# A change to a kernel

A Trainium2 kernel in raw Bass. Each change is traced through the code before it is run; then its result is given, and at the end why.

## The inputs

From the reference program:

~~~python
D_MODEL = 1024
BATCH = 1
SEQ = 256
DEPTH = 1
HEAD_DIM = 64
N_Q_HEADS = 8
N_KV_HEADS = 2
WINDOW = 128
ATT_BLOCK = 128
N_BUCKETS = 32
MAX_DISTANCE = 128
REC_HEADS = 4
REC_KEY_DIM = 128
REC_VAL_DIM = 128
REC_CHUNK = 64
D_FF = 2816
PLE_DIM = 256
EPS = 1e-6
ATT_Q_W = N_Q_HEADS * HEAD_DIM
ATT_KV_W = N_KV_HEADS * HEAD_DIM
REC_K_W = REC_HEADS * REC_KEY_DIM
REC_V_W = REC_HEADS * REC_VAL_DIM
IN_W = ATT_Q_W + 2 * ATT_KV_W + 2 * REC_K_W + 2 * REC_V_W + 2 * D_MODEL
DEPTH_2 = 2
SB_HEADS = 8
SB_HEAD_DIM = 64
SB_WIDTH = SB_HEADS * SB_HEAD_DIM
RW_HEADS = 8
RW_HEAD_DIM = 64
RW_WIDTH = RW_HEADS * RW_HEAD_DIM
RW_DECAY_LORA = 64
RW_AAA_LORA = 64
RW_GATE_LORA = 160
RW_GN_EPS = 64e-5
RW_IN = 3 * RW_WIDTH + RW_DECAY_LORA + RW_AAA_LORA + RW_GATE_LORA
HYB_IN = 3 * SB_WIDTH + RW_IN
HYB_OUT = SB_WIDTH + RW_WIDTH
MLA_HEADS = 16
MLA_NOPE = 64
MLA_ROPE = 32
MLA_V = 64
MLA_Q_RANK = 384
MLA_KV_RANK = 256
MLA_DOWN = MLA_Q_RANK + MLA_KV_RANK + MLA_ROPE
def setup_inputs(seed=0):
    out = dict(first_inputs(seed))
    for name, value in second_inputs(seed + 1).items():
        if name != "x":
            out[name + "_2"] = value
    return out
def setup_inputs(seed=0):
    import zlib
    import numpy as np
    out = dict(_drawn_inputs(seed))
    spreads = {}
    factors = {'rec_norm': 3.056,
     'norm_ple': 5.269,
     'ffn_conv_b_2': 8.0,
     'ple_gate_norm_2': 5.81,
     'rw_w2_2': 3.13,
     'rw_a0_2': 4.102,
     'rw_k_k_2': 4.266,
     'rw_k_a_2': 3.017,
     'rw_ln_w_2': 3.019,
     'rw_ln_b_2': 8.0,
     'mla_q_norm_2': 8.0,
     'mla_kv_norm_2': 5.951}
    for name, (base, spread) in spreads.items():
        noise = np.random.default_rng([zlib.crc32(name.encode()), seed]).standard_normal(out[name].shape)
        drawn = base * np.exp(spread * noise) if base else spread * noise
        out[name] = __import__('jax').numpy.asarray(drawn.astype(out[name].dtype))
    for name, factor in factors.items():
        out[name] = (out[name] * factor).astype(out[name].dtype)
    return out
~~~

## The kernel

This version passes the check below. Parts that the changes do not touch are left out, as marked.

~~~python
from contextlib import ExitStack
import numpy as np
import concourse.bass as bass
from concourse import mybir
F32 = mybir.dt.float32
F32R = mybir.dt.float32r
I32 = mybir.dt.int32
U8 = mybir.dt.uint8
ALU = mybir.AluOpType
ACT = mybir.ActivationFunctionType
AX = mybir.AxisListType
P = 128
SEQ = 256
TT = SEQ // P
D = 1024
KD = D // P
F = 2816
KF = F // P
GROUPS = KF // 2
BAY = 2048
BAYS = 6
# ... lines 22 to 25 left out
class Signal:
    def __init__(self, ctx, nc, name, book, new):
        self.sem = ctx.enter_context(nc.semaphore(name))
        self.name, self.book, self.new, self.count = name, book, new, 0
    def inc(self, *event, by=1):
        self.count += by
        assert (self.name, event) not in self.new, (self.name, event)
        self.new[self.name, event] = self.count
        return self.sem, by
    def at(self, *event):
        if self.book:
            return self.sem, self.book[self.name, event]
        return self.sem, 1
# ... lines 39 to 44 left out
    def at_group(self, i, f, g, *event):
        if not self.book:
            return self.sem, 1
        first = g if g < 4 or g == GROUPS - 1 else 2 + g % 2
# ... lines 49 to 111 left out
    places, at = {}, 0
# ... lines 113 to 128 left out
def lay_out(x):
# ... lines 130 to 140 left out
    for name, at in vector_places().items():
        v = names[name].reshape(-1, min(P, names[name].size))
        cols[0:v.shape[1], at:at + v.shape[0]] = v.T
    hyb, down = x["hyb_w_in_2"][0], x["mla_w_down_2"][0]
# ... lines 145 to 155 left out
    for n, (key, _) in enumerate(MIX_COLUMNS):
        if key[0] == "ri":
            out["mix_in"][n] = evens_first(out["mix_in"][n], 256).reshape(P, -1)
    for n, (key, _) in enumerate(HYB_COLUMNS):
# ... lines 160 to 170 left out
N_CONSTS = 4
# ... lines 172 to 176 left out
def in_halves(t):
    return t.rearrange("p (a b) -> p b a" if len(t.shape) == 2 else "p k (a b) -> p k b a", a=2)
def two_halves(t):
    return t.rearrange("p (a b) -> p a b" if len(t.shape) == 2 else "p k (a b) -> p k a b", a=2)
def back_in_order(t):
    return t.rearrange("p (b a) -> p a b" if len(t.shape) == 2 else "p k (b a) -> p k a b", a=2)
def build(nc, I, scratch, out, book):
    new = {}
    ctx = ExitStack()
    with ctx:
# ... lines 187 to 190 left out
        bay = sb("weight_bays", [P, BAYS, BAY])
        bay_lo = nc.alloc_sbuf_tensor_at("weights_second_parts", [P, BAYS, BAY], F32R, offset=nc.sbuf_base - 4 * BAYS * BAY)
        h = sb("h", [P, KD, SEQ])
        sq = sb("squares", [P, KD, SEQ])
        mixer_lo = nc.alloc_sbuf_tensor_at("mixer_x_second_part", [P, KD, SEQ], F32R, offset=nc.sbuf_base - 4 * KD * SEQ)
        xT = sb("xT", [P, KD, SEQ])
        mixer_hi = nc.alloc_sbuf_tensor_at("mixer_x_first_part", [P, KD, SEQ], F32R, offset=nc.sbuf_base - 4 * KD * SEQ)
        emb = sb("embedding", [P, KD, SEQ])
# ... lines 199 to 208 left out
        pT = sb("pT", [P, 3, 2, SEQ])
# ... lines 210 to 215 left out
        def carve_split(at, name, *shape):
            end = at + int(np.prod(shape))
            assert end <= ARENA, end
            return nc.alloc_sbuf_tensor_at(name, [P, *shape], F32R, offset=arena_byte + 4 * at), end
# ... lines 220 to 227 left out
        hidT, at = carve(0, 2, 2, SEQ)
        gatev, at = carve(at, 2, 2, SEQ)
        gluT, at = carve(at, 2, 2, SEQ)
        glu2, at = carve(at, 2, 2, SEQ)
# ... lines 232 to 239 left out
        ps = ctx.enter_context(nc.psum_tensor("ps", [P, 8, 512], F32))
        column = vector_places()
        def col(name, j=0):
            if name == "norm_ffn1":
                return first_gains[:, j:j + 1]
            return cols[:, column[name] + j:column[name] + j + 1]
        chunks, plan = {}, []
        def chunk(key, view, rows=slice(0, P)):
# ... lines 248 to 254 left out
        def ffn_chunks(f):
            first = len(chunks)
# ... lines 257 to 261 left out
        for n, (key, _) in enumerate(MIX_COLUMNS):
# ... lines 263 to 270 left out
        for key in (("wk", 0), ("wk", 1), ("wr", 0), ("wr", 1), "lora_in"):
            flat_chunk(key, hyb_in[key])
        flat_chunk("lora_in_tail", I["lora_in_tail"][0])
        for key in (("wv", 0), ("wv", 1), ("sq", 0)):
# ... lines 275 to 277 left out
        for key in (("sq", 1), ("sk", 0), ("sk", 1), ("sv", 0), ("sv", 1)):
# ... lines 279 to 299 left out
        consts_in = signal("constants_in")
# ... lines 301 to 308 left out
        h_ready = signal("h_ready")
# ... lines 310 to 319 left out
        emb_p = signal("embedding_projected")
        emb_a = signal("embedding_kept")
# ... lines 322 to 326 left out
        second_halves, _ = carve(8192, 2, 2, SEQ)
# ... lines 328 to 335 left out
        w_hi_ready = signal("weights_first_part_ready")
        w_lo_d = signal("weights_second_part_by_vector")
# ... lines 338 to 345 left out
        rqT, at = carve(0, RH, SEQ)
        kT, at = carve(at, RH, SEQ)
        fT, at = carve(at, RH, SEQ)
        bT, at = carve(at, RH, SEQ)
        vR, at = carve(at, TT, 512)
        zT, at = carve(at, 2, RH, SEQ)
        orec, _ = carve(at - 2 * RH * SEQ, TT, 512)
        osq, _ = carve(at - RH * SEQ, TT, 512)
        AT, at = carve(at, 3, RH, P)
        sgT, at = carve(at, RH, SEQ)
        akT, at = carve(at, 2, SEQ)
        gT, at = carve(at, 16, SEQ)
        att_hi, at = carve_split(at, "attended_first_part", 4, SEQ)
        rec_hi, at = carve_split(at, "recurrent_first_part", 4, SEQ)
        att_lo, _ = carve_split(at, "attended_second_part", 4, SEQ)
        aqT, at = carve(at, 4, SEQ)
        av, at = carve(at, TT, P)
        sc, at = carve(at, AH, 384)
        pbT, at = carve(at, 4, 384)
        assert at <= ARENA - 2 * BAY
        vT = pbT[:, 0, 0:SEQ]
        bias, at = carve(22528, AH, 384)
        late_hi, _ = carve_split(ARENA - 2 * BAY, "gate_weights_first_parts", 2, BAY)
        mT, _ = carve(0, KD, SEQ)
        rec_lo, _ = carve_split(19712, "recurrent_second_part", 4, SEQ)
        rows_hi = {("att_proj", 0): late_hi[:, 0], ("att_proj", 1): late_hi[:, 1],
                   ("rec_proj", 0): carve_split(2048, "rec_proj_first_parts_0", BAY)[0][:], ("rec_proj", 1): carve_split(17664, "rec_proj_first_parts_1", BAY)[0][:],
                   ("mix_out", 0): late_hi[:, 0], ("mix_out", 1): late_hi[:, 1],
                   ("mix_out", 2): carve_split(4096, "mix_out_first_parts_2", BAY)[0][:], ("mix_out", 3): carve_split(6144, "mix_out_first_parts_3", BAY)[0][:]}
# ... lines 375 to 380 stand in the diff
        den = sb("softmax_sum", [P, AH, 2])
        esink = sb("sink_exp", [P, AH, 2])
        sinkb = sb("sinks", [P, AH])
        lbc = sb("lower_bound", [P, RH])
# ... lines 385 to 410 left out
        pgate, _ = carve(0, KD, SEQ)
        sqg, _ = carve(4096, KD, SEQ)
        outb, _ = carve(4096, TT, D)
# ... lines 414 to 429 left out
        G, _ = carve(0, 2, 8, 4, P)
        pfT, at = carve(0, 15, SEQ + 1)
# ... lines 432 to 435 left out
        dm0, at = carve(at, RWT, SEQ)
        aT, at = carve(at, RWT, SEQ)
        kk, at = carve(at, RWT, SEQ)
        ktmp, at = carve(at, RWT, SEQ)
        at = max(at, 8192)
        xm, at = carve(at, 15, SEQ)
        obT = xm[:, 0:4]
        bonus = xm[:, 4:8]
        AR, at = carve(at, RWT, 2, 2, P)
        Bk, at_k = carve(at, RWT, SEQ)
        Kk, at_k = carve(at_k, RWT, SEQ)
        M1, _ = carve(at, 4, 4, HALF)
        at = at_k
        at += 16 * P
        YX, at = carve(at, 4, 4, P)
        rs, _ = carve(at - 2048 - 2048, 8, 64)
        us, _ = carve(at - 2048 - 2048 + 512, 8, 64)
        s0, _ = carve(14080, RWT, 2, 64)
        yv, _ = carve(at - 2048 - 2048 + 1024, 2, 8, 64)
        qaT, at = carve(at, 4, SEQ)
        kaT, at = carve(at, 4, SEQ)
        va, at = carve(at, TT, 512)
        lsp, at = carve(at, 2, 2, 384)
        wst, at = carve(at, 2, 2, 384)
        ysq, _ = carve(at - 3072, 2, 8, 64)
        oa_hi, oa_lo = mixer_hi[:, 0:4], mixer_hi[:, 4:8]
        ob_hi, _ = carve_split(20480, "recurrent_outputs_first_part", 4, SEQ)
        ob_lo, _ = carve_split(21504, "recurrent_outputs_second_part", 4, SEQ)
# ... lines 464 to 472 left out
        row_heads, _ = carve(12544, RWT, P)
        heads_in = signal("row_heads_in")
        key_rows, _ = carve(13056, SEQ)
# ... lines 476 to 498 left out
        hyb_hi, _ = carve_split(16128, "hybrid_weights_first_parts", 2, BAY)
        hyb_hi0, _ = carve_split(23296, "first_hybrid_weights_first_parts", BAY)
        esq0, _ = carve(20224, KD, SEQ)
# ... lines 502 to 518 left out
        cl_hi, at = carve_split(0, "latent_first_part", 5, SEQ)
        cl_lo, at = carve_split(at, "latent_second_part", 5, SEQ)
        qtok, at = carve(at, TT, MH, QH)
        ktok2, at = carve(at, TT, MH, QH)
        assert at <= 10240
        qkT, at = carve(10240, 3, 2, SEQ)
        msc, at = carve(at, 6, 384)
        mpb, at = carve(at, 4, 384)
        assert at <= 16384
        vtk, at = carve(16384, TT, MH, 64)
        rt, at = carve(at, 4, TT * MH * 16)
        mo_hi, at = carve_split(at, "mla_output_first_part", KD, SEQ)
        mlsq, at = carve(at, 5, SEQ)
        esq, at = carve(at, KD, SEQ)
        krT, at = carve(at, SEQ)
        krot, at = carve(at, TT, 32)
        down_hi, _ = carve_split(4096, "downward_weights_first_parts", 2, BAY)
# ... lines 536 to 544 left out
        def mla_o_views(n):
            raw = bay[:, chunks["mla_o", n] % BAYS]
# ... lines 547 to 602 left out
        def bay_view(key, offset, shape):
            b = bay[:, chunks[key] % BAYS, offset:offset + int(np.prod(shape))]
            return b.rearrange("p (a b) -> p a b", a=shape[0]) if len(shape) == 2 else b
# ... lines 606 to 609 left out
        def used_up_to(key, i=None):
            n = chunks[key] + 1
            return used.sem, n if i is None else i * BAYS + n
        def wait_weights(eng, key, i=None):
            c = chunks[key]
            count = 16 * (c // BAYS + 1)
            eng.wait_ge(landed[c % BAYS].sem, count if i is None else i * 16 + count)
# ... lines 617 to 629 left out
        def split_views(f, kind, g):
            c = ffn_chunk(kind, g)
            raw = bay[:, chunks[f, c] % BAYS]
# ... lines 633 to 644 left out
        def _(sp):
# ... lines 646 to 649 left out
                sp.dma_start(pT[:], I["pT"]).then_inc(consts_in.sem, 16)
# ... lines 651 to 661 left out
            for kind, key, *rest in plan:
# ... lines 663 to 668 left out
                def group_load(n, i=None):
# ... lines 670 to 672 left out
                    else:
                        first = (kind == "up") * GROUPS + g
# ... lines 675 to 699 left out
        def _(pe):
            def weights(key, i=None):
                c = chunks[key]
                count = 16 * (c // BAYS + 1)
                pe.wait_ge(landed[c % BAYS].sem, count if i is None else i * 16 + count)
# ... lines 705 to 739 left out
            def add_squares_behind(stage, q):
                n = key_after(stage)
                if n == "mla" and q < PAIRS - 1:
# ... lines 743 to 745 left out
                if n == "hyb":
# ... lines 747 to 753 left out
                for c in range(factors):
                    for t in range(TT):
                        mm = nc.tensor.matmul(ps[:, b, c * SEQ + t * P:c * SEQ + (t + 1) * P], ones[:, 0:P], diag[:, 2 * c + t], start=True, stop=True)
                mm.then_inc(*spread_p.inc(n))
# ... lines 758 to 770 stand in the diff
                    through(mm, key)
            def embedding_kept(eng, stage, q):
                eng.wait_ge(*emb_a.at(stage, q))
            by_halves = (in_halves(x_hi[:]), in_halves(x_lo[:]))
# ... lines 775 to 789 left out
            def half_features(f, kind, half, dst, hi, lo):
                ks = range(4 * half, 4 * half + 4)
                event = ("half",) if half == 0 else ()
                pe.wait_ge(*w_hi_ready.at(f, 0, kind, 0, *event))
# ... lines 794 to 803 left out
                pe.wait_ge(*w_lo_d.at(f, 0, kind, 0, *event))
# ... lines 805 to 824 left out
            def ffn(f):
                def into_hidden(g, i=None):
# ... lines 827 to 835 left out
                    if g == 0:
                        wait_split(pe, (w_hi_ready, w_lo_d), f, "gate", 0)
                        through(first_features(f, [ps[:, 4 + j, 0:SEQ] for j in range(2)], *parts["gate"], False), gate)
                        wait_split(pe, (w_hi_ready,), f, "up", 0)
                        split_features(ps[:, 4, SEQ:2 * SEQ], *parts["up"], 0, wait_rests=lambda: wait_split(pe, (w_lo_d,), f, "up", 0))
# ... lines 841 to 843 left out
                    for n, key in enumerate((gate, up)):
                        kind = ("gate", "up")[n]
                        wait_split(pe, (w_hi_ready,), f, kind, g, i)
# ... lines 847 to 916 left out
            def wait_mix(m, rests=True):
                pe.wait_ge(*w_hi_ready.at(MIX_CHUNKS[m]))
# ... lines 919 to 921 left out
            def wait_rests(key):
                pe.wait_ge(*w_lo_d.at(key))
# ... lines 924 to 942 left out
            def wait_hyb(m):
                pe.wait_ge(*w_hi_ready.at(HYB_CHUNKS[m]))
# ... lines 945 to 961 left out
            def project_features(name, first, second, b0, bank_free=None):
                for n in range(2):
                    hi, lo = (t.rearrange("p (a b) -> p a b", a=2) for t in rows_views((name, n))[1:])
                    pe.wait_ge(*w_hi_ready.at(name, n))
                    pe.wait_ge(*w_lo_d.at(name, n))
                    for tile in range(KD):
                        if bank_free and n == 0 and tile % 2 == 0:
                            pe.wait_ge(*bank_free(tile // 2))
                        dst = ps[:, b0 + tile // 2, tile % 2 * SEQ:(tile % 2 + 1) * SEQ]
                        for m, (w, x) in enumerate(((hi, first), (lo, first), (hi, second))):
                            for j in range(2):
                                mm = nc.tensor.matmul(dst, w[:, j, tile * P:(tile + 1) * P], in_halves(x[:, 2 * n + j]), start=(n + j + m + tile % 2 == 0),
# ... lines 974 to 977 left out
            def whole_x(n):
                for q in range(PAIRS):
                    pe.wait_ge(*x_d.at(n, q))
            def mix1():
# ... lines 982 to 990 stand in the diff
                mix_features(3, 3)
                for n in range(2):
                    pe.wait_ge(*proj_a.at("rf", n))
                    mix_tokens(4 + n, n)
# ... lines 995 to 1109 left out
                            mm.then_inc(*acc_ready.inc("mix1", tile // 2))
# ... lines 1111 to 1145 left out
            def hyb():
# ... lines 1147 to 1396 left out
                for n in range(4):
                    hi, lo = (t.rearrange("p (a b) -> p a b", a=2) for t in hyb_out_views(n)[1:])
                    first, second, at = (oa_hi, oa_lo, 2 * n) if n < 2 else (ob_hi, ob_lo, 2 * n - 4)
# ... lines 1400 to 1415 left out
                            mm.then_inc(*acc_ready.inc("hyb", tile // 2))
# ... lines 1417 to 1441 left out
                        mm.then_inc(*acc_ready.inc("mla", tile // 2))
                if tiles[-1] == KD - 1:
                    through(mm, ("mla_o", n))
            def mla():
# ... lines 1446 to 1607 left out
        def _(act):
# ... lines 1609 to 1637 left out
            def split_weights(f, g, i=None, which=slice(0, None)):
                for kind, of in split_steps(g)[which]:
                    raw, hi, _ = split_views(f, kind, of)
                    c = ffn_chunk(kind, of)
                    wait_weights(act, (f, c), i)
                    if c >= HI_BAYS:
                        act.wait_ge(*used_up_to((f, c - HI_BAYS), i))
                    nc.scalar.activation(hi, raw, ACT.Copy).then_inc(*w_hi_ready.inc(f, g, kind, of - g))
                    if g >= 2 and kind == "up":
                        split_hidden(f, g - 1, i, g, "before")
            def keep_second_halves(f, g, i, kind):
                n = int(kind == "up")
                act.wait_ge(*used_up_to((f, ffn_chunk(kind, g)), i))
                nc.scalar.activation(two_halves(second_halves[:, n]), back_in_order(ps[:, 4 + 2 * n:6 + 2 * n, SEQ:2 * SEQ]), ACT.Copy).then_inc(*second_half_kept.inc(f, g, kind))
# ... lines 1652 to 1683 left out
            def keep(dst, b, key, *event, func=ACT.Copy):
                act.wait_ge(*used_up_to(key))
# ... lines 1686 to 1700 left out
            def prep(m):
                raw, hi, _ = mix_views(m)
                wait_weights(act, MIX_CHUNKS[m])
                if m < 3:
                    act.wait_ge(*used_up_to(("ffn1", 3 * GROUPS - 3 + m)))
                elif m < len(MIX_SLOT):
                    act.wait_ge(*used_up_to(MIX_CHUNKS[m - (3 if m < 12 else 2)]))
                elif m < len(MIX_SLOT) + 2:
                    act.wait_ge(*att_d.at("biased", AH - 1))
                else:
                    act.wait_ge(*used_up_to(MIX_CHUNKS[m - 2]))
                nc.scalar.activation(hi, raw, ACT.Copy).then_inc(*w_hi_ready.inc(MIX_CHUNKS[m]))
# ... lines 1713 to 1718 stand in the diff
                embedding("ple1", 4, pairs=(2, 3))
                lower_bound()
                for n in range(2):
                    prep(2 + n)
# ... lines 1723 to 1761 left out
                def first_parts_of_rows(*key):
                    raw, hi, _ = rows_views(key)
                    wait_weights(act, key)
                    nc.scalar.activation(hi, raw, ACT.Copy).then_inc(*w_hi_ready.inc(*key))
                act.wait_ge(*used_up_to(MIX_CHUNKS[-1]))
# ... lines 1767 to 1770 left out
                for t in range(TT):
# ... lines 1772 to 1774 left out
                    nc.scalar.activation(osq[:, t], ps[:, 6 + t], ACT.Square).then_inc(*rec_a.inc("squares", t))
# ... lines 1776 to 1782 left out
                for n in range(2):
                    act.wait_ge(*used_up_to(("att_proj", n)))
                    first_parts_of_rows("mix_out", n)
                for n in range(4):
                    act.wait_ge(*att_d.at("merged", n))
                    p = slice(2 * n, 2 * n + 2)
                    nc.scalar.activation(mixer_hi[:, p], mT[:, p], ACT.Copy).then_inc(*x_hi_a.inc("mix_out", n))
# ... lines 1790 to 1795 left out
                nc.scalar.activation(pbT[:, hd % 4], ps[:, turned_bank(hd), 0:384], ACT.Copy).then_inc(*att_a.inc("turned", hd))
            def keep_embedding(stage, q):
                act.wait_ge(*(emb_p.at(stage, q) if q < PAIRS - 1 else used_up_to((f"{stage}_proj", 0))))
            def embedding(stage, b0, gain=None, pairs=range(PAIRS)):
# ... lines 1800 to 1814 stand in the diff
                if m < 2:
                    act.wait_ge(*used_up_to((FFN_BEFORE["ple20"], 3 * GROUPS - 1)))
                elif m == 2:
                    act.wait_ge(*used_up_to(("ple20_gate", 3)))
                elif m >= 5:
                    act.wait_ge(*used_up_to(MLA_CHUNKS[m - 3]))
                nc.scalar.activation(hi, raw, ACT.Copy).then_inc(*w_hi_ready.inc(MLA_CHUNKS[m]))
            def prep_hyb(m):
                raw, hi, _ = hyb_views(m)
                wait_weights(act, HYB_CHUNKS[m])
                if 0 < m < 3:
                    act.wait_ge(*used_up_to(("ple1_gate", 3)))
                elif m >= 3:
                    act.wait_ge(*used_up_to(HYB_CHUNKS[m - 3]))
                nc.scalar.activation(hi, raw, ACT.Copy).then_inc(*w_hi_ready.inc(HYB_CHUNKS[m]))
            def ple(stage, gain, each_pair):
                def split_gate(n):
                    key = (f"{stage}_gate", n)
                    raw, hi, _ = ple_views(key)
                    wait_weights(act, key)
                    act.wait_ge(*used_up_to((f"{stage}_gate", 0) if n == 3 else (FFN_BEFORE[stage], 3 * GROUPS - 3 + n)))
                    nc.scalar.activation(hi, raw, ACT.Copy).then_inc(*w_hi_ready.inc(key))
                split_gate(0)
                split_gate(1)
                arrive(stage, gain)
# ... lines 1840 to 1847 stand in the diff
                    if n < 3:
                        act.wait_ge(*ple_d.at(stage, n))
                        g = pgate[:, 2 * n:2 * n + 2]
                        nc.scalar.activation(g, g, ACT.Sigmoid).then_inc(*ple_a.inc(stage, n))
# ... lines 1852 to 1859 left out
                if stage == "ple21":
                    for k, event in ((6, ("half",)), (7, ())):
                        act.wait_ge(*h_ready.at("all", 3, *event))
                        nc.scalar.activation(sq[:, k], h[:, k], ACT.Square).then_inc(*squared.inc("all", 3, *event))
                        ins = nc.scalar.activation(xT[:, k], h[:, k], ACT.Copy, scale=col("final_norm", k))
# ... lines 1865 to 1867 left out
            def hyb():
                prep_hyb(1)
                act.dma_start(row_heads[0:8], I["row_heads"]).then_inc(heads_in.sem, 16)
                prep_hyb(2)
# ... lines 1872 to 1877 stand in the diff
                    act.wait_ge(*used_up_to(key))
                    if key == ("wk", 0):
                        act.wait_ge(*mix_g.at("zero"))
                    nc.scalar.activation(two_halves(pfT[0:rows, tile:tile + tiles, 1:]),
                                         back_in_order(ps[0:rows, b, 0:tiles * SEQ].rearrange("p (a b) -> p a b", a=tiles)), ACT.Copy).then_inc(*rw_in.inc(key))
                def keep_stick(name, n, b, dst, scale=1.0):
                    act.wait_ge(*used_up_to((name, n)))
                    src = ps[:, b].rearrange("p (a b) -> p a b", a=2)
                    if name != "sv":
                        dst, src = two_halves(dst), back_in_order(src)
                    nc.scalar.activation(dst, src, ACT.Copy, scale=scale).then_inc(*stick_in.inc(name, n))
# ... lines 1889 to 1914 left out
                for key, dst, b, bias_name, event in (("w2", lw, 4, "w0", "decay"), ("a2", aT, 6, "a0", "rate")):
                    act.wait_ge(*used_up_to(key))
# ... lines 1917 to 1925 left out
                nc.scalar.activation(sfac[:], sfac[:], ACT.Exp, scale=-KAPPA).then_inc(*pre_a.inc("exps"))
# ... lines 1927 to 1951 left out
                def stick_weights(g):
                    act.wait_ge(*stick_p.at("sums", g))
                    nc.scalar.activation(wst[:, g % 2], ps[:, STICK_BANK[g]:STICK_BANK[g] + 2, 0:384], ACT.Exp).then_inc(*stick_a.inc("weights", g))
# ... lines 1955 to 1990 left out
                def squares_of_outputs(c):
                    act.wait_ge(*sol_d.at("centred", c))
                    nc.scalar.activation(ysq[:, c], yv[:, c], ACT.Square).then_inc(*sol_a.inc("squares", c))
# ... lines 1994 to 1996 left out
                def first_parts_of_rows(n):
                    raw, hi, _ = hyb_out_views(n)
                    wait_weights(act, ("hyb_out", n))
                    act.wait_ge(*sol_p.at("y", n // 2))
                    nc.scalar.activation(hi, raw, ACT.Copy).then_inc(*w_hi_ready.inc("hyb_out", n))
# ... lines 2002 to 2014 left out
                act.wait_ge(*rot_d.at("angles"))
                nc.scalar.activation(cosv[:], cosv[:], ACT.Sin)
                nc.scalar.activation(sinv[:], sinv[:], ACT.Sin).then_inc(*rot_a.inc("rot"))
            def mla():
# ... lines 2019 to 2024 stand in the diff
                for n in range(3):
                    act.wait_ge(*used_up_to(("down", n)))
                    prep_mla(3 + n)
                    tiles = range(2 * n, min(2 * n + 2, 5))
                    nc.scalar.activation(two_halves(mlsq[:, 2 * n:2 * n + len(tiles)]),
                                         back_in_order(ps[:, n, 0:SEQ * len(tiles)].rearrange("p (a s) -> p a s", s=SEQ)), ACT.Square)
                    for j in tiles:
                        gain = col("q_norm", j) if j < 3 else col("kv_norm", j - 3)
                        ins = nc.scalar.activation(two_halves(cl_hi[:, j]), back_in_order(ps[:, n, j % 2 * SEQ:(j % 2 + 1) * SEQ]), ACT.Copy, scale=gain)
                    ins.then_inc(*lat_a.inc("c", n))
                nc.scalar.activation(two_halves(krT[0:32]), back_in_order(ps[0:32, 3, 0:SEQ]), ACT.Copy).then_inc(*lat_a.inc("kr"))
# ... lines 2036 to 2040 left out
                def first_parts_of_rows(n, half):
                    raw, hi, _ = mla_o_views(n)
# ... lines 2043 to 2046 left out
                    if (n, half) == (1, 0):
                        act.wait_ge(*sums_p.at("latent"))
                        act.wait_ge(*rb_ready.at("ple21", "e"))
                    if (n, half) == (2, 0):
                        act.wait_ge(*used_up_to(("ukv", 1)))
                    c = slice(half * D, half * D + D)
                    ins = nc.scalar.activation(hi[:, c], raw[:, c], ACT.Copy)
                    ins.then_inc(*(w_hi_ready.inc("mla_o", n) if half else w_hi_ready.inc("mla_o", n, "half")))
# ... lines 2055 to 2088 left out
            for q in range(PAIRS):
                act.wait_ge(*x_in[q].last())
                for k in (2 * q, 2 * q + 1):
                    ins = nc.scalar.activation(x_hi[:, k], h[:, k], ACT.Copy, scale=col("norm_ffn1", k))
                ins.then_inc(*x_hi_a.inc("ffn1", q))
            def first_squares(q):
                nc.scalar.activation(sq[:, 2 * q:2 * q + 2], h[:, 2 * q:2 * q + 2], ACT.Square).then_inc(*squared.inc("ffn1", q))
            def split_half(kind, half):
                raw, hi, _ = split_views("ffn1", kind, 0)
# ... lines 2098 to 2101 left out
                part = slice(half * BAY // 2, (half + 1) * BAY // 2)
                nc.scalar.activation(hi[:, part], raw[:, part], ACT.Copy).then_inc(*w_hi_ready.inc("ffn1", 0, kind, 0, *(() if half else ("half",))))
# ... lines 2104 to 2107 left out
            split_half("up", 0)
            first_squares(2)
            split_half("up", 1)
            first_squares(3)
# ... lines 2112 to 2117 stand in the diff
            embedding("ple1", 4, pairs=(0,))
            mix1()
            act.wait_ge(*used_up_to(("mix_out", 0)))
            split_weights("ffn2", 0)
            arrive("ffn2", "norm_ffn2")
            ffn("ffn2", False, between=rotary_cos_sin)
            ple("ple1", "norm_ple", squares)
            hyb()
            act.wait_ge(*used_up_to(("hyb_out", 0)))
# ... lines 2127 to 2129 left out
            ple("ple20", "ple_gate_norm0", squares)
            mla()
            act.wait_ge(*used_up_to(("mla_o", 0)))
# ... lines 2133 to 2135 left out
            def squares_and_gains(n, q):
                squares(n, q)
                for k in (2 * q, 2 * q + 1):
                    ins = nc.scalar.activation(xT[:, k], h[:, k], ACT.Copy, scale=col("final_norm", k))
# ... lines 2140 to 2143 left out
            for half in range(2):
                nc.scalar.activation(outb[:, 0, half * 512:(half + 1) * 512], bank(half), ACT.Copy, scale=rstd[:, 0:1]).then_inc(*out_a.inc(half))
# ... lines 2146 to 2149 left out
        def _(pool):
# ... lines 2151 to 2165 left out
            def scaled_embedding(stage):
                pool.wait_ge(*rb_ready.at(stage, "e"))
                for q in range(PAIRS):
                    pool.wait_ge(*emb_a.at(stage, q))
# ... lines 2170 to 2176 left out
            def mix1():
                pool.wait_ge(*x_lo_d.at("mix1", PAIRS - 1))
                nc.gpsimd.memset(AT[:], 0.0).then_inc(*rec_g.inc("zero"))
                for n, m in enumerate(LV):
# ... lines 2181 to 2188 left out
                    nc.gpsimd.tensor_tensor(z[:, :, m:2 * m], b[:, :, m:2 * m], mid, ALU.subtract).then_inc(*rec_g.inc("differences", n))
            def hyb():
                pool.wait_ge(*h_ready.at("hyb", PAIRS - 1))
# ... lines 2192 to 2217 left out
                def weights(g):
                    pool.wait_ge(*stick_a.at("weights", g))
                    before(wst[:, g % 2], "weights", g)
# ... lines 2221 to 2235 left out
            def mla():
# ... lines 2237 to 2265 left out
        def _(dve):
# ... lines 2267 to 2322 left out
            def added(key, scale, last):
                def update(q, part):
                    dve.wait_ge(*(acc_ready.at(key, q) if q < PAIRS - 1 else used_up_to(last)))
                    projected = ps[:, MLA_OUT_BANK[q] if key == "mla" else q].rearrange("p (a s) -> p a s", a=2)
                    if key in FFN_STAGES or key in ("mla", "mix1", "hyb"):
                        for k in range(2):
                            ins = v.scalar_tensor_tensor(two_halves(part)[:, k], back_in_order(projected)[:, k], scale, two_halves(part)[:, k], ALU.mult, ALU.add)
                        return ins
                    return v.scalar_tensor_tensor(part, projected, scale, part, ALU.mult, ALU.add)
                return update
            def factors(*n, b, at=0, slot=0):
                dve.wait_ge(*sums_p.at(*n))
                v.tensor_scalar(msq[:, at:at + 2], ps[:, b, 0:2], 1.0 / D, EPS, ALU.mult, ALU.add).then_inc(*mean_ready.inc(*n))
# ... lines 2336 to 2342 left out
            def rest_of_mix(m):
                raw, hi, lo = mix_views(m)
                dve.wait_ge(*w_hi_ready.at(MIX_CHUNKS[m]))
                v.tensor_tensor(lo, raw, hi, ALU.subtract).then_inc(*w_lo_d.inc(MIX_CHUNKS[m]))
            def rest_of_hyb(m):
# ... lines 2348 to 2353 stand in the diff
                dve.wait_ge(*w_hi_ready.at(key))
                v.tensor_tensor(lo, raw, hi, ALU.subtract).then_inc(*w_lo_d.inc(key))
            def rest_of_mla(m):
                raw, hi, lo = mla_views(m)
                dve.wait_ge(*w_hi_ready.at(MLA_CHUNKS[m]))
                v.tensor_tensor(lo, raw, hi, ALU.subtract).then_inc(*w_lo_d.inc(MLA_CHUNKS[m]))
            def split_x(n, gain, b):
                dve.wait_ge(*spread_p.at(n))
                for k in range(KD):
# ... lines 2363 to 2368 stand in the diff
                    v.tensor_tensor(mixer_lo[:, p], sq[:, p], mixer_hi[:, p], ALU.subtract).then_inc(*x_lo_d.inc(n, q))
            def by_token(t):
                return t.rearrange("p (a b) -> p a b", a=2).unsqueeze(1).to_broadcast([P, 2, 2, P])
            def rest_of_hidden(f, g, i, *event):
                wait_hidden(dve, hid_hi_ready, f, g, i)
                v.tensor_tensor(hid_lo[:, g % 2], hidT[:, g % 2], hid_hi[:, g % 2], ALU.subtract).then_inc(*hid_lo_ready.inc(f, *event))
            def rest_of_weights(f, g, i=None, which=slice(0, None)):
                for kind, of in split_steps(g)[which]:
                    raw, hi, lo = split_views(f, kind, of)
                    dve.wait_ge(*w_hi_ready.at_group(i, f, g, kind, of - g))
                    v.tensor_tensor(lo, raw, hi, ALU.subtract).then_inc(*w_lo_d.inc(f, g, kind, of - g))
            def ffn(f, conv, between=None):
                def group(g, i=None):
# ... lines 2382 to 2387 left out
                    first, second = (hidT[:, s], gpad[:, s, :, 2:2 + SEQ]) if conv else (gluT[:, s], hidT[:, s])
                    columns = {"gate": slice(0, SEQ), "up": slice(SEQ, 2 * SEQ)}
                    def scale(dst, kind):
# ... lines 2391 to 2397 left out
                    if g >= 2:
                        dve.wait_ge(*used_up_to((f, ffn_chunk("out", g - 2)), i))
                    if g in (0, 1, GROUPS - 1):
                        dve.wait_ge(*used_up_to((f, ffn_chunk("up", g)), i))
# ... lines 2402 to 2463 left out
            def mix1():
# ... lines 2465 to 2545 left out
                def rest_of_rows(*key):
                    raw, hi, lo = rows_views(key)
# ... lines 2548 to 2569 left out
                for n in range(2):
                    part = slice(2 * n, 2 * n + 2)
                    dve.wait_ge(*rec_d.at("recT", n))
                    v.tensor_copy(rec_hi[:, part], sgT[:, part]).then_inc(*rec_d.inc("first", n))
                for n in range(2):
                    part = slice(2 * n, 2 * n + 2)
                    dve.wait_ge(*rec_d.at("first", n))
                    v.tensor_tensor(rec_lo[:, part], sgT[:, part], rec_hi[:, part], ALU.subtract).then_inc(*rec_d.inc("rest", n))
                rest_of_rows("rec_proj", 0)
                rest_of_rows("rec_proj", 1)
                def rest_of_merged(n):
                    p = slice(2 * n, 2 * n + 2)
                    dve.wait_ge(*x_hi_a.at("mix_out", n))
                    v.tensor_tensor(mixer_lo[:, p], mT[:, p], mixer_hi[:, p], ALU.subtract).then_inc(*x_lo_d.inc("mix_out", n))
                dve.wait_ge(*att_a.at("gates"))
                for n in range(4):
                    dve.wait_ge(*(att_p.at("att_proj", n) if n < 3 else used_up_to(("att_proj", 1))))
# ... lines 2587 to 2591 left out
                for n in range(4):
                    dve.wait_ge(*(att_p.at("rec_proj", n) if n < 3 else used_up_to(("rec_proj", 1))))
# ... lines 2594 to 2611 left out
            def ple(stage, gain):
# ... lines 2613 to 2618 left out
                if stage != "ple1":
                    dve.wait_ge(*emb_d.at(stage))
                def scale(n):
                    dve.wait_ge(*used_up_to((f"{stage}_gate", n)))
                    v.tensor_tensor(two_halves(pgate[:, 2 * n:2 * n + 2]), back_in_order(ps[:, 4 + n].rearrange("p (a s) -> p a s", a=2)), by_token(rb[:]),
                                    ALU.mult).then_inc(*ple_d.inc(stage, n))
                def add(n):
                    g, part = pgate[:, 2 * n:2 * n + 2], h[:, 2 * n:2 * n + 2]
                    dve.wait_ge(*ple_a.at(stage, n))
                    if stage == "ple1":
                        dve.wait_ge(*emb_a.at(stage, n))
                    step(v.tensor_tensor(g, g, emb[:, 2 * n:2 * n + 2], ALU.mult))
                    v.tensor_tensor(part, part, g, ALU.add).then_inc(*h_ready.inc(key_after(stage), n))
                def scale_last(j):
                    dve.wait_ge(*(used_up_to((f"{stage}_gate", 3)) if j else gate_p.at(stage)))
                    v.tensor_tensor(two_halves(pgate[:, 6 + j]), back_in_order(ps[:, (7, 5)[j], 0:SEQ]), two_halves(rb[:]),
                                    ALU.mult).then_inc(*ple_d.inc(stage, 3, j))
                def add_last(j):
                    g, part = pgate[:, 6 + j], h[:, 6 + j]
                    dve.wait_ge(*ple_a.at(stage, 3, j))
                    if stage == "ple1":
# ... lines 2640 to 2645 stand in the diff
                scale(2)
                add(1)
                scale_last(0)
                add(2)
# ... lines 2650 to 2652 left out
                if stage == "ple1":
                    rest_of_hyb(0)
                if stage == "ple20":
                    rest_of_mla(0)
            def hyb():
                sums = ps[:, 4, 0:4].rearrange("p (t c) -> p c t", c=2)
                dve.wait_ge(*sums_p.at("hyb"))
                v.tensor_scalar(msq[:, 0:2], sums[:, 0], 1.0 / D, EPS, ALU.mult, ALU.add)
                step(v.tensor_scalar(msq[:, 4:6], sums[:, 0], EPS / D, EPS * EPS, ALU.mult, ALU.add))
                v.scalar_tensor_tensor(msq[:, 2:4], sums[:, 1], 1.0 / D, msq[:, 4:6], ALU.mult, ALU.add).then_inc(*mean_ready.inc("hyb"))
                dve.wait_ge(*rstd_ready.at("hyb"))
# ... lines 2664 to 2666 left out
                ins.then_inc(*diag_ready.inc("hyb"))
# ... lines 2668 to 2772 left out
                def rest_of_rows(n):
                    raw, hi, lo = hyb_out_views(n)
# ... lines 2775 to 2823 left out
                for n in range(2):
# ... lines 2825 to 2828 left out
                    part = obT[:, 2 * n:2 * n + 2]
# ... lines 2830 to 2866 left out
            def mla():
# ... lines 2868 to 2873 left out
                def rest_of_latent(n):
                    dve.wait_ge(*lat_a.at("c", n))
                    for j in range(2 * n, min(2 * n + 2, 5)):
                        gain = col("q_norm", j) if j < 3 else col("kv_norm", j - 3)
# ... lines 2878 to 2880 left out
                v.tensor_tensor(mlsq[:, 0], mlsq[:, 0], mlsq[:, 1], ALU.add).then_inc(*lat_d.inc("squares", 0))
# ... lines 2882 to 2913 left out
                def second_parts_of_rows(n, half):
                    raw, hi, lo = mla_o_views(n)
                    c = slice(half * D, half * D + D)
                    dve.wait_ge(*(w_hi_ready.at("mla_o", n) if half else w_hi_ready.at("mla_o", n, "half")))
                    ins = v.tensor_tensor(lo[:, c], raw[:, c], hi[:, c], ALU.subtract)
                    if half:
                        ins.then_inc(*w_lo_d.inc("mla_o", n))
                for i in range(1, MH + LAG_V + 1):
# ... lines 2922 to 2943 left out
                    if hd >= 0 and hd % 2:
                        k = hd // 2
                        dve.wait_ge(*mla_a.at("out", k))
                        v.tensor_tensor(mixer_lo[:, k], ps[:, 2 + k % 2, 0:256], mo_hi[:, k], ALU.subtract).then_inc(*mla_d.inc("out", k))
# ... lines 2948 to 2951 left out
            def entry(f, update, gain):
                rest_of_weights(f, 0)
                arrive(f, update, gain)
# ... lines 2955 to 2959 left out
            for kind in ("gate", "up"):
                raw, hi, lo = split_views("ffn1", kind, 0)
                for half in range(2):
                    event = ("ffn1", 0, kind, 0, *(() if half else ("half",)))
                    part = slice(half * BAY // 2, (half + 1) * BAY // 2)
                    dve.wait_ge(*w_hi_ready.at(*event))
                    v.tensor_tensor(lo[:, part], raw[:, part], hi[:, part], ALU.subtract).then_inc(*w_lo_d.inc(*event))
# ... lines 2967 to 2969 left out
            factors("ffn1", b=0)
            rest_of_weights("ffn1", 1, which=slice(0, 1))
            keep_factors("ffn1", b=1)
            dve.wait_ge(*bias_p.at("t"))
# ... lines 2974 to 2979 stand in the diff
            rest_of_mix(1)
            v.tensor_tensor(lbd[:], cols[:, column["lb0"]:column["lb0"] + RH], cols[:, column["lb1"]:column["lb1"] + RH],
                            ALU.subtract).then_inc(*lb_d.inc("logit"))
            dve.wait_ge(*lb_a.at("lb"))
            v.tensor_scalar(omlb[:], lbc[:], -1.0, 1.0, ALU.mult, ALU.add).then_inc(*lb_d.inc("one_minus"))
            mix1()
            entry("ffn2", added("mix1", 1.0, ("mix_out", 3)), "norm_ffn2")
            ffn("ffn2", False, between=rotary_angles)
            ple("ple1", "norm_ple")
            hyb()
            entry("conv0", added("hyb", 1.0, ("hyb_out", 3)), "conv_norm0")
            ffn("conv0", True)
            ple("ple20", "ple_gate_norm0")
            mla()
            entry("conv1", added("mla", 1.0, ("mla_o", 3)), "conv_norm1")
            ffn("conv1", True)
            ple("ple21", "ple_gate_norm1")
            dve.wait_ge(*sums_p.at("all"))
            v.tensor_scalar(msq[:, 0:2], ps[:, 4, 0:2], 1.0 / D, EPS, ALU.mult, ALU.add).then_inc(*mean_ready.inc("all"))
# ... lines 2999 to 3016 left out
    _, book = program({})
    nc, _ = program(book)
    r = run_bass_kernel_spmd(nc, [{f"in_{n}": a for n, a in arrays.items()}], core_ids=[0])
    return r.results[0]["out"]
~~~

## The check

Each version is built for the chip and then run in the instruction-level simulator with its race detector on. The run must end, and the outputs must be finite and agree with the reference within bounds. A version can fail by a data race, a semaphore race, a deadlock, NaN or inf, wrong values, a read of memory that it has not written, or a refusal by the build. The simulator fills memory that was never written with NaN and refuses most reads of bytes that still belong to an earlier tile.

## Change 1, to the kernel above

~~~diff
--- before.py
+++ after.py
@@ -375,6 +375,10 @@
         def rows_views(key):
             c = chunks[key] % BAYS
             return bay[:, c], rows_hi[key], bay_lo[:, c]
+        pT_hi, pT_lo = mixer_hi[:, 4:6], mixer_hi[:, 6:8]
+        def embedding_views(key):
+            c = chunks[key] % BAYS
+            return bay[:, c], mixer_lo[:].rearrange("p a b -> p (a b)"), bay_lo[:, c]
         mx = sb("score_max", [P, AH, 2])
         mx3 = sb("score_max_by_block", [P, AH, 3])
         nmx = sb("minus_max", [P, AH, 2])
@@ -758,13 +762,15 @@
             def embed(stage, n, b0, pairs):
                 key = (f"{stage}_proj", 0)
                 if 0 in pairs:
-                    weights(key)
-                w = bay_view(key, 0, [2, D])
+                    pe.wait_ge(*w_hi_ready.at(*key))
+                    pe.wait_ge(*w_lo_d.at(*key))
+                hi, lo = (t.rearrange("p (a b) -> p a b", a=2) for t in embedding_views(key)[1:])
                 for q in pairs:
                     for j in (2 * q, 2 * q + 1):
-                        for k in range(2):
-                            mm = nc.tensor.matmul(ps[:, b0 + q, j % 2 * SEQ:(j % 2 + 1) * SEQ], w[:, k, j * P:(j + 1) * P], pT[:, n, k],
-                                                  start=(k == 0), stop=(k == 1))
+                        for m, (w, x) in enumerate(((hi, pT_hi), (lo, pT_hi), (hi, pT_lo))):
+                            for k in range(2):
+                                mm = nc.tensor.matmul(ps[:, b0 + q, j % 2 * SEQ:(j % 2 + 1) * SEQ], w[:, k, j * P:(j + 1) * P], in_halves(x[:, k]),
+                                                      start=(m + k == 0), stop=(m == 2 and k == 1))
                     if q < PAIRS - 1:
                         mm.then_inc(*emb_p.inc(stage, q))
                 if PAIRS - 1 in pairs:
@@ -982,9 +988,9 @@
                 pe.wait_ge(consts_in.sem, 16 * N_CONSTS)
                 embed("ple1", 0, 4, (0,))
                 add_last_pair_first("mix1", 0)
-                embed("ple1", 0, 4, (1,))
+                embed("ple1", 0, 4, (1, 2))
                 spread("mix1", 1)
-                embed("ple1", 0, 4, (2, 3))
+                embed("ple1", 0, 4, (3,))
                 mix_features(0, 0)
                 mix_features(1, 1)
                 mix_features(2, 2)
@@ -1713,6 +1719,8 @@
             def mix1():
                 for q in range(PAIRS):
                     act.wait_ge(*x_d.at("mix1", q))
+                    if q == 2:
+                        act.wait_ge(*used_up_to(("ple1_proj", 0)))
                     nc.scalar.activation(mixer_hi[:, 2 * q:2 * q + 2], sq[:, 2 * q:2 * q + 2], ACT.Copy).then_inc(*x_hi_a.inc("mix1", q))
                     if q == 0:
                         embedding("ple1", 4, pairs=(1,))
@@ -1800,15 +1808,22 @@
                 for q in pairs:
                     keep_embedding(stage, q)
                     if gain is None:
-                        nc.scalar.activation(emb[:, 2 * q:2 * q + 2], ps[:, b0 + q].rearrange("p (a s) -> p a s", a=2), ACT.Copy).then_inc(*emb_a.inc(stage, q))
+                        nc.scalar.activation(two_halves(emb[:, 2 * q:2 * q + 2]), back_in_order(ps[:, b0 + q].rearrange("p (a s) -> p a s", a=2)), ACT.Copy).then_inc(*emb_a.inc(stage, q))
                         continue
                     if q == 0:
                         act.wait_ge(*sums_p.at({"ple20": "hyb", "ple21": "mla"}[stage]))
-                    sqr = nc.scalar.activation((esq if stage == "ple21" else esq0)[:, 2 * q:2 * q + 2], ps[:, b0 + q].rearrange("p (a s) -> p a s", a=2), ACT.Square)
+                    sqr = nc.scalar.activation(two_halves((esq if stage == "ple21" else esq0)[:, 2 * q:2 * q + 2]), back_in_order(ps[:, b0 + q].rearrange("p (a s) -> p a s", a=2)), ACT.Square)
                     sqr.then_inc(*emb_sq.inc(stage, q))
                     for k in (2 * q, 2 * q + 1):
-                        ins = nc.scalar.activation(emb[:, k], ps[:, b0 + q, k % 2 * SEQ:(k % 2 + 1) * SEQ], ACT.Copy, scale=col(gain, k))
+                        ins = nc.scalar.activation(two_halves(emb[:, k]), back_in_order(ps[:, b0 + q, k % 2 * SEQ:(k % 2 + 1) * SEQ]), ACT.Copy, scale=col(gain, k))
                     ins.then_inc(*emb_a.inc(stage, q))
+            def first_parts_of_embedding(stage, n):
+                key = (f"{stage}_proj", 0)
+                raw, hi, _ = embedding_views(key)
+                act.wait_ge(consts_in.sem, 16 * N_CONSTS)
+                wait_weights(act, key)
+                nc.scalar.activation(pT_hi, pT[:, n], ACT.Copy)
+                nc.scalar.activation(hi, raw, ACT.Copy).then_inc(*w_hi_ready.inc(*key))
             def prep_mla(m):
                 raw, hi, _ = mla_views(m)
                 wait_weights(act, MLA_CHUNKS[m])
@@ -1840,8 +1855,10 @@
                 split_gate(2)
                 split_gate(3)
                 if stage == "ple1":
+                    first_parts_of_embedding("ple20", 1)
                     prep_hyb(0)
                 if stage == "ple20":
+                    first_parts_of_embedding("ple21", 2)
                     prep_mla(0)
                     prep_mla(1)
                 for n in range(4):
@@ -1872,6 +1889,8 @@
                 embedding("ple20", 0, "ple_norm0", (0,))
                 for q in range(PAIRS):
                     act.wait_ge(*x_d.at("hyb", q))
+                    if q == 2:
+                        act.wait_ge(*used_up_to(("ple20_proj", 0)))
                     nc.scalar.activation(mixer_hi[:, 2 * q:2 * q + 2], sq[:, 2 * q:2 * q + 2], ACT.Copy).then_inc(*x_hi_a.inc("hyb", q))
                 embedding("ple20", 0, "ple_norm0", range(1, PAIRS))
                 def keep_rw(key, tile, b, tiles=2, rows=P):
@@ -2019,6 +2038,8 @@
                 embedding("ple21", 0, "ple_norm1", (0,))
                 for q in range(PAIRS):
                     act.wait_ge(*x_d.at("mla", q))
+                    if q == 2:
+                        act.wait_ge(*used_up_to(("ple21_proj", 0)))
                     nc.scalar.activation(mixer_hi[:, 2 * q:2 * q + 2], sq[:, 2 * q:2 * q + 2], ACT.Copy).then_inc(*x_hi_a.inc("mla", q))
                 embedding("ple21", 0, "ple_norm1", (1, 2, 3))
                 prep_mla(2)
@@ -2112,6 +2133,7 @@
             split_weights("ffn1", 0, which=slice(2, None))
             ffn("ffn1", False, between=store_bias, last=load_bias)
             act.wait_ge(cols_in.sem, 16)
+            first_parts_of_embedding("ple1", 0)
             prep(0)
             prep(1)
             arrive("mix1")
@@ -2348,6 +2370,12 @@
                 raw, hi, lo = hyb_views(m)
                 dve.wait_ge(*w_hi_ready.at(HYB_CHUNKS[m]))
                 v.tensor_tensor(lo, raw, hi, ALU.subtract).then_inc(*w_lo_d.inc(HYB_CHUNKS[m]))
+            def rest_of_embedding(stage, n):
+                key = (f"{stage}_proj", 0)
+                raw, hi, lo = embedding_views(key)
+                dve.wait_ge(*w_hi_ready.at(*key))
+                v.tensor_tensor(pT_lo, pT[:, n], pT_hi, ALU.subtract)
+                v.tensor_tensor(lo, raw, hi, ALU.subtract).then_inc(*w_lo_d.inc(*key))
             def rest_of_gate(stage, n):
                 key = (f"{stage}_gate", n)
                 raw, hi, lo = ple_views(key)
@@ -2363,6 +2391,7 @@
                     ins = v.scalar_tensor_tensor(sq[:, k], h[:, k], gain(k), ps[:, b, 0:SEQ], ALU.mult, ALU.mult)
                     if k % 2:
                         ins.then_inc(*x_d.inc(n, k // 2))
+                dve.wait_ge(*used_up_to(({"mix1": "ple1_proj", "hyb": "ple20_proj", "mla": "ple21_proj"}[n], 0)))
                 for q in range(PAIRS):
                     p = slice(2 * q, 2 * q + 2)
                     dve.wait_ge(*x_hi_a.at(n, q))
@@ -2640,6 +2669,10 @@
                         dve.wait_ge(*emb_a.at(stage, 3))
                     step(v.tensor_tensor(g, g, emb[:, 6 + j], ALU.mult))
                     v.tensor_tensor(part, part, g, ALU.add).then_inc(*h_ready.inc(key_after(stage), 3, *(() if j else ("half",))))
+                if stage == "ple1":
+                    rest_of_embedding("ple20", 1)
+                if stage == "ple20":
+                    rest_of_embedding("ple21", 2)
                 scale(0)
                 scale(1)
                 add(0)
@@ -2974,6 +3007,7 @@
             v.tensor_copy(tabd[:], ps[0:AH, 3, 0:384]).then_inc(*bias_d.inc("t"))
             ffn("ffn1", False)
             rest_of_mix(0)
+            rest_of_embedding("ple1", 0)
             arrive("mix1", added("ffn1", 0.5, ("ffn1", 3 * GROUPS - 1)))
             factors("mix1", b=0)
             split_x("mix1", lambda k: col("norm_mix", k), 1)
~~~

### Trace

1. The diff, hunk by hunk.
 - 375: names `pT_hi`/`pT_lo` as `mixer_hi[:, 4:6]`/`[:, 6:8]`. `embedding_views` returns the bay, all of `mixer_lo` flattened to 2048, and `bay_lo`.
 - 758: `embed` waits `w_hi_ready` and `w_lo_d` instead of the landing, and runs three products of split operands with `in_halves`.
 - 982: the PE order becomes embed (0), sums, embed (1, 2), `spread`, embed (3).
 - 1713, 1872, 2019: ACT waits `used_up_to((..._proj, 0))` before the x first part of pair 2.
 - 1800: PSUM evacuations are reordered by halves; `first_parts_of_embedding` is new.
 - 1840, 2112: calls of it, before `prep_hyb(0)`, `prep_mla(0)`, and `arrive("mix1")`.
 - 2348: `rest_of_embedding` on DVE.
 - 2363: `split_x` gains a wait between its two loops.
 - 2640, 2974: calls of `rest_of_embedding`.

2. Operand shapes. BAY = 2048 floats and `mixer_lo` is KD*SEQ = 8*256 = 2048, so the hi view fits. As `p (a b) -> p a b` with a=2 it is [P, 2, 1024], and `w[:, k, j*P:(j+1)*P]` for j up to 7 ends at 1024. `pT_hi` is [P, 2, 256]; `x[:, k]` is [P, 256], which `in_halves` accepts. All matmul operands are now F32R. The output is 256 columns of one bank, and four pairs with b0 = 4 fill banks 4 to 7. Start is at m+k=0 and stop at m=2, k=1: six products for each of two column groups in a bank, one group finishing before the next starts, so the bit clearing described by the Trainium skill's PSUM page costs no open group. Shapes close.

3. Column order. The matmul writes columns in `b a` order, and `back_in_order` on the source with `two_halves` on the destination undoes it in all three evacuations: the plain copy, the squares, and the scaled copy. Consistent with the evacuations elsewhere, such as `keep_rw`.

4. Who writes the new operands. ACT writes `pT_hi`, then `hi` with the `w_hi_ready` increment; DVE waits it, writes `pT_lo`, then `lo` with `w_lo_d`. PE waits both. The first of each pair carries no increment, but ScalarE and VectorE queues are strict FIFO in the Trainium skill's PSUM page, and the increment sits on the later instruction. `pT` itself is covered by the `consts_in` wait on ACT, and the bay by `wait_weights`, so removing `weights(key)` from `embed` loses nothing. Every operand is written before its first read.

5. What memory is `mixer_lo`? The code reads `sq = sb("squares", [P, KD, SEQ])` and at once `mixer_lo = nc.alloc_sbuf_tensor_at(..., offset=nc.sbuf_base - 4 * KD * SEQ)`. 4*8*256 = 8192 bytes per partition is exactly the size of `sq`, which was just allocated, so `mixer_lo` is `sq` under another dtype. The same form makes `bay_lo` the bay, and `xT` is `mixer_hi`. The old subtraction in `split_x`, `mixer_lo[:, p]` from `sq[:, p]` and `mixer_hi[:, p]`, is therefore done in place. The embedding's hi weights now live in the bytes of `sq`.

6. Question: can anything write `sq` between the ACT copy of hi and the last embedding matmul? `split_x` does: it waits `spread_p.at(n)` and then loops k = 0..7 writing `sq[:, k]`. The new wait, `dve.wait_ge(*used_up_to(...))`, stands after that loop, so it guards only the in-place subtraction.

7. The mix1 trips on PE are embed (0), sums, embed (1, 2), `spread("mix1", 1)`, embed (3). `spread` increments `spread_p` on its last matmul, which is before embed (3). Embed (3) has j = 6 and 7. For k=0 its weights are hi elements 768 to 1023, which is `sq[:, 3]`; for k=1 they are elements 1792 to 2047, which is `sq[:, 7]`. DVE, released by `spread_p`, writes `sq[:, 0]` up to `sq[:, 7]`, including 3 and 7. Nothing in the printed lines makes these writes wait for embed (3): the only wait on `used_up_to(("ple1_proj", 0))` in this function comes later. PE reads and DVE writes of the same bytes are unordered.

8. Could the wait at `x_hi_a` or the one at ACT's pair 2 cover it? Both come after `x_d`, which the `sq` writes themselves increment; neither holds those writes back. The suspicion stands.

9. Squares as a second writer. The body of `squares` and of `arrive` is left out, so where the mix1 squares go is not shown. The printed `first_squares` and the final ple21 squares write `sq`, which suggests that the same bytes are also overwritten earlier, before embed (1, 2). In `ple`, the hi copy for ple20 precedes the per-pair passes that receive `squares`, with the same suspicion. The finding of step 7 does not depend on this.

10. Deadlock, briefly. `split_x` waits for ple1_proj used up; embed (3) needs only operands ready by then. ACT's wait at q == 2 needs the same. `spread` needs DVE's diagonal, produced before `split_x`. No cycle in the printed lines for mix1; the PE order in hyb and mla is left out. Keys such as `("ple1_proj", 0)` are incremented once each, so the assertion in `inc` holds.

11. Weighing. Shapes, halves order and readiness close. The fault is the hi weights placed in `sq`: DVE overwrites them while PE still reads them for pair 3, on some schedules, without an ordering wait. Wrong values could follow, but the race detector is on and the accesses are unordered at the first embedding. The forecast is a data race.

Verdict before the run: it fails with a data race (chance of passing: 4 in 100).

### Result

The version failed with a data race.

~~~text
RaceCondition: Single-core race (core 0)
WRITE(squares) without proper synchronization with prior op READ(mixer_x_second_part_50) which is PE instruction #1352, but this WRITE is only synchronized with PE instructions through #1311.
Prior Instruction I-1366 :  PE Matmult out=[dt.float32@ps_set+2048:[[4096, 128], [1, 256]]] in=[dt.float32r@mixer_x_first_part_51_set+1536:[[2048, 128], [1, 128], [128, 2]], dt.float32r@mixer_x_second_part_50_set:[[2048, 128], [1, 128]]] start_tensor_calc=False stop_tensor_calc=False tile_size=(128, 128) tile_position=(0, 0) 
Current Instruction I-8906 : ACT Activation wait:S[h_ready]>=1 out=[dt.float32@squares_set:[[2048, 128], [1, 512]]] in=[dt.float32@h_set:[[2048, 128], [1, 512]], 0, 1, 0] func=ActivationFunctionType.Square  update:S[squares_summed]++1
~~~

## Trying a fix

Steps 5 and 9 found it: `mixer_lo` is `sq`. The read is pair 0's `hi`-by-`pT_lo` product (PSUM offset 2048, moving offset 1536). The write is ACT's 512-element Square, ordered after PE #1311, not #1352. Embedding `hi` needs arena bytes idle through `embed`, at all three stages.

~~~diff
--- before.py
+++ after.py
@@ -377,7 +377,9 @@
             return bay[:, c], rows_hi[key], bay_lo[:, c]
         pT_hi, pT_lo = mixer_hi[:, 4:6], mixer_hi[:, 6:8]
+        embedding_hi = {f"{stage}_proj": carve_split(start, f"{stage}_proj_first_parts", BAY)[0][:]
+                        for stage, start in (("ple1", 2048), ("ple20", 6144), ("ple21", 2048))}
         def embedding_views(key):
             c = chunks[key] % BAYS
-            return bay[:, c], mixer_lo[:].rearrange("p a b -> p (a b)"), bay_lo[:, c]
+            return bay[:, c], embedding_hi[key[0]], bay_lo[:, c]
         mx = sb("score_max", [P, AH, 2])
         mx3 = sb("score_max_by_block", [P, AH, 3])
@@ -1821,4 +1823,6 @@
                 key = (f"{stage}_proj", 0)
                 raw, hi, _ = embedding_views(key)
+                before = {"ple1": "ffn1", "ple20": FFN_BEFORE["ple1"], "ple21": FFN_BEFORE["ple20"]}[stage]
+                act.wait_ge(*used_up_to((before, 3 * GROUPS - 1)))
                 act.wait_ge(consts_in.sem, 16 * N_CONSTS)
                 wait_weights(act, key)
~~~

The squares and `split_x` no longer share bytes with `hi`. Offsets 2048 and 6144 avoid `pgate`, `down_hi` and the padded rows of `pfT`, and the new wait holds ACT until the preceding feed-forward stage has finished. The risks are arena users, the aliases of `xT` and the PE order at hyb and mla, all in left-out lines. A second race or a deadlock there is possible, so passing is only somewhat more likely than failing. Chance of passing: 60 in 100.

The patched version passed the check.

The run confirms that moving the weights out of `sq` cures the fault; the patched version was not run on a chip. The offsets were a guess at left-out arena users, and no run tested a stage alone. They avoid `down_hi` and `pfT` only stage by stage: 6144 lies inside `down_hi`, 2048 inside `pfT`. "all in left-out lines" is false of `xT`, whose alias `mixer_hi` is printed, and of many arena users: the printed `cl_lo`, at 1280 to 2559, shares bytes with the ple21 weights at 2048. `split_x` keeps a needless `used_up_to` wait.

## Why change 1 failed

The rule is that two engines' accesses to the same bytes, at least one of them a write, need an order through semaphores, direct or by a chain; here a read and a later write had none. The Trainium skill's big-picture page calls unsynced concurrent access to the same memory a real hazard, so the values on a chip could be wrong too (not run). Before the change `embed` read its weights from the bay and its moving operand from `pT`, so none of its reads touched the squares' bytes and no such order was needed.

The trace in hindsight. The forecast was right, and steps 5 and 7 hold. The reported pair is the one step 9 only suspected, an ACT square; steps 7 and 11 put the weight on a later one, "DVE overwrites them while PE still reads them for pair 3". That later overlap recounts correctly in the code. The result settles step 9's doubt for mix1: the squares do go to `sq`, and the reported read is pair 0's. For ple20 and ple21 the doubt stays open, since the patched version moves the weights at all three stages. Steps 9 and 10 rest partly on left-out lines. The patched version does not have step 7's overlap.

To carry over. When a change parks new data in an existing buffer, find every name allocated over the same bytes and list all writers of each, on every engine, until the last read of the new data. Order the first write of the new data after the last use of the old data as well. A wait before one of those writers leaves the earlier ones free.
